# A change to a kernel

A Trainium2 kernel in raw Bass. Each change is traced through the code before it is run; then its result is given, and at the end why.

## The inputs

From the reference program:

~~~python
D_MODEL = 1024
BATCH = 1
SEQ = 256
DEPTH = 2
GRID_W = 64
CTX_LEN = 256
MLA_HEADS = 8
QK_NOPE = 64
QK_ROPE = 32
V_DIM = 64
Q_LORA = 256
KV_LORA = 128
Q_BLOCK = 128
ROPE_BASE = 10000.0
ATTN_SCALE = (QK_NOPE + QK_ROPE) ** -0.5
ATTN_W = MLA_HEADS * V_DIM
POOL_WINDOWS = (2, 4, 8, 16)
POOL_GROUPS = 4
POOL_W = D_MODEL // 2
POOL_GC = POOL_W // POOL_GROUPS
IN_W = Q_LORA + KV_LORA + QK_ROPE + POOL_W
IN_SPLITS = (Q_LORA, Q_LORA + KV_LORA, Q_LORA + KV_LORA + QK_ROPE)
MIX_W = ATTN_W + POOL_W
FNET_GROUPS = 4
FNET_GC = D_MODEL // FNET_GROUPS
D_FF_DENSE = 2816
N_EXPERTS = 8
TOP_K = 2
D_FF_EXPERT = 3584
N_EVEN = (DEPTH + 1) // 2
N_ODD = DEPTH // 2
EPS = 1e-6
kernel_name = "hybrid_mla_pool_fnet_moe_prefix_dit"
_drawn_inputs = setup_inputs
def setup_inputs(seed: int = 0) -> dict:
    key = jax.random.key(seed)
    ks = iter(jax.random.split(key, 32))
    D = D_MODEL
    HQ = MLA_HEADS * (QK_NOPE + QK_ROPE)
    HKV = MLA_HEADS * (QK_NOPE + V_DIM)
    def nrm(shape, scale):
        return jax.random.normal(next(ks), shape, jnp.float32) * scale
    return {
        "x": nrm((BATCH, SEQ, D), 1.0),
        "c": nrm((BATCH, D), 1.0),
        "ctx": nrm((BATCH, CTX_LEN, D), 1.0),
        "c_ctx": nrm((D,), 1.0),
        "ada_w": nrm((DEPTH, D, 6 * D), 0.5 * D ** -0.5),
        "ada_b": nrm((DEPTH, 6 * D), 0.02),
        "norm_mix_g": 1.0 + nrm((DEPTH, D), 0.02),
        "norm_ffn_g": 1.0 + nrm((DEPTH, D), 0.02),
        "mix_in_w": nrm((N_EVEN, D, IN_W), D ** -0.5),
        "cq_norm_g": 1.0 + nrm((N_EVEN, Q_LORA), 0.02),
        "ckv_norm_g": 1.0 + nrm((N_EVEN, KV_LORA), 0.02),
        "w_uq": nrm((N_EVEN, Q_LORA, HQ), Q_LORA ** -0.5),
        "w_ukv": nrm((N_EVEN, KV_LORA, HKV), KV_LORA ** -0.5),
        "pool_w": nrm((N_EVEN, POOL_GROUPS, POOL_GC, POOL_GC), POOL_GC ** -0.5),
        "pool_scale": 1.0 + nrm((N_EVEN, POOL_W), 0.02),
        "mix_out_w": nrm((N_EVEN, MIX_W, D), MIX_W ** -0.5),
        "ffn_w1": nrm((N_EVEN, D, D_FF_DENSE), D ** -0.5),
        "ffn_w3": nrm((N_EVEN, D, D_FF_DENSE), D ** -0.5),
        "ffn_w2": nrm((N_EVEN, D_FF_DENSE, D), D_FF_DENSE ** -0.5),
        "fnet_out_w": nrm((N_ODD, D, D), D ** -0.5),
        "router_w": nrm((N_ODD, D, N_EXPERTS), D ** -0.5),
        "moe_w1": nrm((N_ODD, N_EXPERTS, D, D_FF_EXPERT), D ** -0.5),
        "moe_w3": nrm((N_ODD, N_EXPERTS, D, D_FF_EXPERT), D ** -0.5),
        "moe_w2": nrm((N_ODD, N_EXPERTS, D_FF_EXPERT, D), D_FF_EXPERT ** -0.5),
        "final_g": 1.0 + nrm((D,), 0.02),
    }
def setup_inputs(seed=0):
    import zlib
    import numpy as np
    out = dict(_drawn_inputs(seed))
    spreads = {}
    factors = {'ctx': 4.238,
     'norm_mix_g': 6.921,
     'norm_ffn_g': 4.216,
     'cq_norm_g': 8.0,
     'ckv_norm_g': 8.0,
     'pool_scale': 6.458,
     'final_g': 2.851}
    for name, (base, spread) in spreads.items():
        noise = np.random.default_rng([zlib.crc32(name.encode()), seed]).standard_normal(out[name].shape)
        drawn = base * np.exp(spread * noise) if base else spread * noise
        out[name] = __import__('jax').numpy.asarray(drawn.astype(out[name].dtype))
    for name, factor in factors.items():
        out[name] = (out[name] * factor).astype(out[name].dtype)
    return out
~~~

## The kernel

This version passes the check below. Parts that the changes do not touch are left out, as marked.

~~~python
import math
from contextlib import ExitStack
import numpy as np
import concourse.bass as bass
from concourse import mybir
F32 = mybir.dt.float32
F32R = mybir.dt.float32r
I32 = mybir.dt.int32
ALU = mybir.AluOpType
ACT = mybir.ActivationFunctionType
AX_X = mybir.AxisListType.X
P = 128
D = 1024
KD = D // P
T = 256
TC = 256
TA = T + TC
GRID_W = 64
HEADS, NOPE, ROPE, VD = 8, 64, 32, 64
QK = NOPE + ROPE
Q_LORA, KV_LORA = 256, 128
# ... lines 22 to 27 stand in the diff
BLOCK = 4 * P
BLOCKS = F_EXPERT // BLOCK
SCALE = float(QK) ** -0.5
EPS = 1e-6
CAP = 96
QUAD = 32
TRIPLES = CAP // QUAD
GROUP = 4
MAX_ROUNDS = -(-T // CAP)
TABLE = EXPERTS * (MAX_ROUNDS + 1)
UNIT = KD * 512
UNIT_SLOTS = 3
PIECE = 2048
RING = 14 * PIECE
# ... lines 42 to 44 left out
SCRATCH = UNIT_SLOTS * UNIT
# ... lines 46 to 48 left out
MIXER_BUFFERS = {"mixin": 3, "mixout": 4, "fnet": 3}
# ... lines 50 to 61 left out
for _name, _n in (("ident", P), ("mean", P), ("before", P), ("rot", QK), ("iota8", EXPERTS),
                  ("slot_of", 2 * P), ("edge", NG * 2 * PAD), ("first_slot", MAX_ROUNDS + 1), ("eps", 1)):
# ... lines 64 to 71 left out
def expert_pieces():
    order = []
    for pair in range(3):
        order += [(w, 2 * pair + d, half) for half in range(2) for w in ("w1", "w3") for d in range(2)]
        if pair:
            order += [("w2", 2 * (pair - 1) + d, half) for d in range(2) for half in range(2)]
    order += [(w, 6, half) for half in range(2) for w in ("w1", "w3")]
    order += [("w2", 4 + d, half) for d in range(2) for half in range(2)]
    return order + [("w2", 6, half) for half in range(2)]
DENSE = dense_pieces()
EXPERT = expert_pieces()
assert BLOCKS == 7
# ... lines 84 to 96 left out
def constants():
    con = np.zeros((P, CONS), np.float32)
    def put(name, a):
        con[:a.shape[0], CON[name][0]:CON[name][1]] = a
    put("ident", np.eye(P))
    put("mean", np.full((P, P), 1.0 / D))
    put("before", np.triu(np.ones((P, P)), 1))
    rot = np.zeros((QK, QK))
    half = ROPE // 4
    for b in (NOPE, NOPE + ROPE // 2):
        for j in range(half):
            rot[b + half + j, b + j] = -1.0
            rot[b + j, b + half + j] = 1.0
    put("rot", rot)
    put("iota8", np.tile(np.arange(EXPERTS), (P, 1)))
    slots = np.concatenate([QUAD * g + np.arange(QUAD) for rows in Y_ROWS for g in rows])
    put("slot_of", np.tile(slots, (P, 1)))
    put("first_slot", np.tile(1.0 + CAP * np.arange(MAX_ROUNDS + 1), (P, 1)))
    put("eps", np.full((P, 1), EPS))
    t = np.arange(T)
    inv = (1.0 / (np.float32(10000.0) ** (np.arange(0, ROPE // 2, 2, dtype=np.float32) / np.float32(ROPE // 2))))
    inv = inv.astype(np.float32)
    angle = np.zeros((ROPE, T), np.float32)
    for b, position in ((0, t // GRID_W), (ROPE // 2, t % GRID_W)):
        a = inv[:, None] * position.astype(np.float32)[None, :]
        angle[b:b + half] = a
        angle[b + half:b + 2 * half] = a
    rope = np.concatenate([np.cos(angle), np.sin(angle)], axis=1).astype(np.float32)
    edge = np.ones((NG, 2, PAD))
    for g, w in enumerate(WINDOWS):
        count = np.clip(t - w // 2 + w, 0, T) - np.clip(t - w // 2, 0, T)
        edge[g] = w / np.stack([count[:PAD], count[-PAD:]])
# ... lines 129 to 135 stand in the diff
    dft = np.concatenate([chan, row], axis=1).astype(np.float32)
    return con, rope, dft
def build(nc, vec_d, con_d, rope_d, x_d, ctx_d, ada_d, mixa_d, mixb_d, attn_d, mixout_d, ffn_d,
          dft_d, fnet_d, router_d, moe_d, out_d):
    ctx = ExitStack()
    with ctx:
        def sb(name, cols, dt=F32):
            return ctx.enter_context(nc.sbuf_tensor(name, [P, cols], dt))
        def sem(name):
            return ctx.enter_context(nc.semaphore(name))
        ring_at = -(-nc.sbuf_base // 32) * 32
        ring = sb("ring", RING + 2 * PIECE)
        sb("split_end", 5 * PIECE)
        tail = nc.alloc_sbuf_tensor_at("tail", [P, 2816], F32, offset=ring_at + 4 * (RING + 11520))
        split = nc.alloc_sbuf_tensor_at("split", [P, 7 * PIECE], F32R, offset=ring_at + 4 * RING)
        xT = sb("xT", KD * T)
        con = sb("con", CONS)
        vec = sb("vec", VECS)
        ada = sb("ada", 2 * 96)
        moda = sb("moda", 5 * KD)
        rstd = sb("rstd", TA)
# ... lines 157 to 164 stand in the diff
            v = t[:, at:at + n]
            if len(dims) == 2:
                return v.rearrange("p (a b) -> p a b", a=dims[0])
            if len(dims) == 3:
                return v.rearrange("p (a b c) -> p a b c", a=dims[0], b=dims[1])
            return v
        def C(name):
            return con[:, CON[name][0]:CON[name][1]]
# ... lines 173 to 176 left out
        scratch = SCRATCH
# ... lines 178 to 188 left out
        pool0 = view(ring, scratch + 12288, NG, PADDED)
        pool_w = view(ring, scratch + 13376, NG, P)
        pool1 = view(ring, scratch + 4096, NG, PADDED)
        pool2 = view(ring, scratch + 4096 + NG * PADDED, NG, PADDED)
# ... lines 193 to 200 left out
        assert scratch + 16384 == RING
# ... lines 202 to 210 left out
        gate_e = view(moe, 0, TRIPLES, 2 * P)
        logits_e = moe[0:EXPERTS, 0:T]
        hiddenT = [view(moe, (n + 1) * TRIPLES * 2 * P, TRIPLES, 2 * P) for n in range(2)]
        assert TABLE == 32 and NG * PADDED == 1088
        slot_gate = small[:, 26:28]
        token_root = small[:, 240:242]
        dense_parts = split[:, 0:2 * SPLITS_DENSE * PIECE].rearrange(
            "p (q n w) -> p q n w", q=SPLITS_DENSE, n=2)
        high_d, low_d = dense_parts[:, :, 0, :], dense_parts[:, :, 1, :]
        h_parts = view(split, 4 * PIECE, 2, KD, T)
# ... lines 221 to 228 stand in the diff
        pick_group = view(split, 4 * PIECE + 2 * D + 2 * T, 2, GROUP * CAP)
        h_tok = [view(split, 2 * PIECE + n * 2 * D, 2, D) for n in range(2)]
        def plain(ap):
            return ap.bitcast(F32)
        vec_in, con_in, x_in, ctx_in = sem("vec_in"), sem("con_in"), sem("x_in"), sem("ctx_in")
        pool_in = sem("pool_in")
        attn_in, rope_in, router_in = sem("attn_in"), sem("rope_in"), sem("router_in")
# ... lines 236 to 266 left out
        spec_ready, spec_high, spec_low = sem("spec_ready"), sem("spec_high"), sem("spec_low")
        rows_high, rows_low = sem("rows_high"), sem("rows_low")
        four_ready, four_high, four_low = sem("four_ready"), sem("four_high"), sem("four_low")
# ... lines 270 to 285 left out
        def add(name, src, cols):
            first_unit.setdefault(name, len(units))
            units.append((src, cols))
        def add_ada(part):
            for u in range(4):
                add(f"ada{part}_{u}", ada_d[part // PARTS, 4 * (part % PARTS) + u], UNIT)
# ... lines 292 to 294 left out
        for part in (1, 2):
            add_ada(part)
        for n in range(2):
            add("mixout", mixout_d[n], KD * 512)
        for n in range(DENSE_UNITS):
            m = min(2, len(DENSE) - 2 * n)
            add(f"ffn{n}", ffn_d[n][:, 0:m * PIECE], m * PIECE)
        add("dft", dft_d, 4 * 512)
        for n in range(2):
            add("fnet", fnet_d[n], KD * 512)
# ... lines 305 to 311 left out
        def piece_view(n):
            u = first_unit[f"ffn{n // 2}"]
            return view(ring, unit_slot(u) * UNIT + (n % 2) * PIECE, PIECE)
        FOUR_SLOTS = (8, 12, 0, 4)
        assert unit_slot(len(units) - 1) == unit_slot(first_unit["fnet"] + 1)
# ... lines 317 to 325 left out
        EARLY = {first_unit["ffn8"]: ((1, 0),), first_unit["ffn10"]: ((3, 3),), first_unit["ffn16"]: ((4, 2), (4, 3)),
                 first_unit["fnet"] + 1: ((4, 1),)}
        HALVES_AFTER = {first_unit[f"ffn{n}"]: [h for h in (2 * n - 5, 2 * n - 4) if 0 <= h < HALVES] for n in range(2, DENSE_UNITS)}
        assert sum(len(hs) for hs in HALVES_AFTER.values()) == HALVES
        MIXER = {"mixin": [(first_unit[name], k, cols) for name, cols in (("mixa", 512), ("mixb", 416))
                           for k in range(0, KD, 2)]}
        for name in ("mixout", "fnet"):
            MIXER[name] = [(first_unit[name] + n, k, 512) for n in range(2) for k in range(0, KD, 2)]
        MIXER_AT = {"mixin": 8192, "mixout": 0, "fnet": 4096}
# ... lines 335 to 341 stand in the diff
            return view(ring, unit_slot(u) * UNIT + k * cols, 2 * cols)
        def mixer_part(m, n):
            _, _, cols, at = mixer_pieces[m]
            return view(split, at + 1024 * n, 2 * cols)
        def half_view(h):
            return view(ring, (10 + h % 2) * PIECE, 4, 512)
        dft_at = unit_slot(first_unit["dft"]) * UNIT
        dft_rows = view(ring, dft_at + 4 * GC, 2, 2, T)
        def landed(step, at):
            return view(ring, piece_slot(step, at) * PIECE, PIECE)
        def landed_all(step, count):
            return view(ring, piece_slot(step, 0) * PIECE, count, PIECE)
        MIX_BANKS, FFN_BANKS, FNET_BANKS = (0, 1, 4, 5), (4, 5, 6, 7), (4, 5, 6, 7)
        CHAN_BANKS, ROW_BANKS = (4, 5, 6, 7), (2, 3, 0, 1)
        RUNS = [(part, (0, 1, 2, 3), 6, 7) for part in range(PARTS)]
        SUM_BANKS = (2, 3, 2)
        RUN_OF = {(part, u): n for n, (part, us, _, _) in enumerate(RUNS) for u in us}
# ... lines 359 to 370 left out
        def _(sp):
            def unit_load(n):
                src, cols = units[n]
# ... lines 374 to 376 left out
                sp.dma_start(ring[:, s * UNIT:s * UNIT + cols], src).then_inc(unit_in[s], 16)
# ... lines 378 to 405 left out
            sp.dma_start(view(ring, scratch + 13376, NG * P), attn_d[:, 2560:]).then_inc(pool_in, 16)
# ... lines 407 to 488 left out
        def _(act):
# ... lines 490 to 497 left out
            def mixer_highs(name, lo=0, hi=None):
                for m in range(first_piece[name] + lo, first_piece[name] + (len(MIXER[name]) if hi is None else hi)):
                    if m - first_piece[name] >= MIXER_BUFFERS[name]:
                        act.wait_ge(mixer_used, m - MIXER_BUFFERS[name] + 1)
                    unit_wait(act, mixer_pieces[m][0])
                    nc.scalar.activation(mixer_part(m, 0), mixer_source(m), ACT.Copy).then_inc(mixer_high, 1)
# ... lines 504 to 508 left out
            def shifts(done, target, halves):
                for k in range(KD):
                    for n, (lo, shift) in enumerate(halves):
                        act.wait_ge(scaled, done + k * len(halves) + n + 1)
                        nc.scalar.activation(target[:, k, lo:lo + T], target[:, k, lo:lo + T], ACT.Identity,
                                             bias=shift(k)).then_inc(h_ready, 1)
            def adac(layer, part, k, who=0):
                at = 96 * layer + 2 * (KD * part + k) + who
# ... lines 517 to 521 left out
            for k in range(KD):
# ... lines 523 to 526 left out
                if k % 2:
                    mixer_highs("mixin", k // 2, k // 2 + 1)
            mixer_highs("mixin", 4, 7)
            act.wait_ge(pads_zero, 2)
            for n in range(2):
# ... lines 532 to 535 left out
                nc.scalar.activation(pool0[:, 2 * n:2 * n + 2, PAD:PAD + T],
                                     bank[1 + n][:, :].rearrange("p (a b) -> p a b", a=2), ACT.Copy).then_inc(mixa_taken, 1)
            mixer_highs("mixin", 7)
# ... lines 539 to 546 left out
            for n, (kind, p) in enumerate(PREP):
# ... lines 548 to 551 left out
                if kind == "q":
                    nc.scalar.activation(queries[0:QK, 2 * p:2 * p + 2, :],
                                         b[0:QK, :].rearrange("p (a b) -> p a b", a=2), ACT.Copy).then_inc(prep_act, 1)
                elif kind == "k":
                    nc.scalar.activation(keys[0:NOPE, 2 * p, :], b[0:NOPE, :], ACT.Copy)
                    nc.scalar.activation(keys[0:NOPE, 2 * p + 1, :], b[NOPE:P, :], ACT.Copy).then_inc(prep_act, 1)
                else:
                    if p == 0:
                        act.wait_ge(pooled, NG)
                    nc.scalar.activation(values[:, p, :], b[:, :], ACT.Copy).then_inc(prep_act, 1)
                if (kind, p) == ("q", 3):
                    act.wait_ge(kr_roped, 1)
                    for hd in range(HEADS):
                        nc.scalar.activation(keys[NOPE:QK, hd, :], krT[NOPE:QK, :], ACT.Copy).then_inc(kr_spread, 1)
            act.wait_ge(pooled, NG)
            def turn_probs(n):
# ... lines 568 to 571 left out
                nc.scalar.activation(probsT[:, hd % 2, :, q * P:(q + 1) * P],
                                     bank[3 + n % 2][:, :].rearrange("p (a b) -> p a b", a=4), ACT.Copy).then_inc(probsT_taken, 1)
# ... lines 574 to 583 left out
            mixer_highs("mixout", 0, MIXER_BUFFERS["mixout"])
            for g in range(NG):
                act.wait_ge(pool_ready, g // 2 + 1)
                nc.scalar.activation(mixed[0][:, NG + g, :], bank[3 + g // 2][:, (g % 2) * T:(g % 2) * T + T], ACT.Copy,
                                     scale=V("pool_scale")[:, g:g + 1]).then_inc(pool_high, 1)
            mixer_highs("mixout", MIXER_BUFFERS["mixout"])
            unit_wait(act, first_unit["ffn0"])
            act.wait_ge(mixer_used, first_piece["mixout"] + 5)
            nc.scalar.activation(high_d[:, 0, :], piece_view(0), ACT.Copy).then_inc(high_ready, 1)
# ... lines 593 to 605 left out
            for q in range(1, len(DENSE)):
# ... lines 607 to 610 left out
                nc.scalar.activation(high_d[:, q % SPLITS_DENSE, :], piece_view(q), ACT.Copy).then_inc(high_ready, 1)
# ... lines 612 to 618 left out
                if done >= 0 and DENSE[done][0] == "w3":
                    g = DENSE[done][1]
                    act.wait_ge(hidden_ready, g + 1)
                    if g >= 2:
                        act.wait_ge(used, DENSE.index(("w2", g - 2)) + 1)
                    nc.scalar.activation(hidden_parts[g % 2][:, 0], hidden_tmp, ACT.Copy).then_inc(hidden_high, 1)
            nc.scalar.activation(small[:, 242:243], C("eps"), ACT.Sqrt)
            squares(KD)
            root(2, per_token(2), token_root)
# ... lines 628 to 642 stand in the diff
            shifts(3 * KD, h, [(0, lambda k: adac(1, 3, k))])
            act.wait_ge(logits_ready, 1)
            nc.scalar.activation(logits_e, bank[4][0:EXPERTS, 0:T], ACT.Copy).then_inc(logits_taken, 1)
            for f in range(4):
                act.wait_ge(tok_ready, f + 1)
                nc.scalar.activation(h_tok[0][:, f // 2, (f % 2) * 512:(f % 2) * 512 + 512], bank[f][:, :], ACT.Copy).then_inc(tok_taken, 1)
            act.wait_ge(gap_ready, 1)
            nc.scalar.activation(small[:, 66:68], small[:, 64:66], ACT.Exp).then_inc(odds_ready, 1)
            def take_gathered(group):
                for k in range(0, KD, 2):
                    act.wait_ge(gathered, KD * group + (k + 1))
                    nc.scalar.activation(x_group[:, k, :], bank[5 + k % 3][:, 0:GROUP * CAP], ACT.Copy).then_inc(x_first, 1)
            def take_y(i, step):
                act.wait_ge(e_used, STEPS * i + step)
                for n in range(2):
                    nc.scalar.activation(y_parts[0][:, n * 512:(n + 1) * 512], bank[3 + n][:, :], ACT.Copy,
                                         scale=slot_gate[:, n:n + 1]).then_inc(y_high[n], 1)
            def gates(i, phase, first):
                n = P if phase == 3 else 2 * P
                act.wait_ge(e_used, STEPS * i + STEP_OF["up", phase, 1] + (first and phase == 0))
                for g in range(TRIPLES):
                    if not (first and phase == 0):
                        act.wait_ge(e_turned, PHASES * TRIPLES * i + TRIPLES * (phase - 1) + g + 1)
                    nc.scalar.activation(gate_e[:, g, 0:n], bank[g][:, 0:n], ACT.Silu).then_inc(e_gate, 1)
            def expert(i, first):
# ... lines 668 to 672 left out
                nc.scalar.activation(slot_gate, bank[6][:, 510:512], ACT.Copy)
                nc.scalar.activation(spread, bank[7][:, :].rearrange("p (a b) -> p a b", a=2), ACT.Copy).then_inc(spread_taken, 1)
# ... lines 675 to 690 left out
        def _(dve):
# ... lines 692 to 696 left out
            def rest(source, parts):
                return nc.vector.tensor_tensor(parts[1], source, plain(parts[0]), ALU.subtract)
            def mixer_lows(name, lo=0, hi=None):
                for m in range(first_piece[name] + lo, first_piece[name] + (len(MIXER[name]) if hi is None else hi)):
                    dve.wait_ge(mixer_high, m + 1)
                    nc.vector.tensor_tensor(mixer_part(m, 1), mixer_source(m), plain(mixer_part(m, 0)),
                                            ALU.subtract).then_inc(mixer_low, 1)
                    u = mixer_pieces[m][0]
                    if m + 1 == len(mixer_pieces) or mixer_pieces[m + 1][0] != u:
                        dve.wait_ge(mixer_low, m + 1)
                        dve.sem_inc(unit_free[unit_slot(u)], 1)
            def modulation(slot, name, lo, layer, part, who=0):
                at = 96 * layer + 2 * KD * part + who
# ... lines 710 to 719 left out
            def take_ada(run):
                dve.wait_ge(ada_ready, run + 1)
                part, us, _, b = RUNS[run]
                at, n = 96 * (part // PARTS) + 32 * (part % PARTS) + 8 * us[0], 8 * len(us)
# ... lines 724 to 772 left out
            def add_projected(name, banks, layer, part):
                for k in range(KD):
                    if name and k % 4 == 0:
                        dve.wait_ge(proj_ready, 2 * (name == "fnet") + k // 4 + 1)
# ... lines 777 to 783 left out
                    at = 96 * layer + 2 * (KD * part + k)
# ... lines 785 to 800 left out
            for k in range(KD):
# ... lines 802 to 806 left out
                rest(h_plain[:, k, :], [p[:, k, :] for p in h_in]).then_inc(in_low, 1)
                if k % 2:
                    mixer_lows("mixin", k // 2, k // 2 + 1)
            mixer_lows("mixin", 4)
# ... lines 811 to 826 left out
            def roped(target, turned, tmp, cols):
                r = slice(NOPE, QK)
                cos, sin = rope[r, 0, :], rope[r, 1, :]
                for c in range(cols):
                    last = nc.vector.tensor_tensor(tmp[r, c * T:(c + 1) * T], turned[r, c * T:(c + 1) * T], sin, ALU.mult)
                for c in range(cols):
                    last = nc.vector.tensor_tensor(target(c), target(c), cos, ALU.mult)
                link(last)
                for c in range(cols):
# ... lines 836 to 851 left out
            def attended(hd):
                dve.wait_ge(pv_ready, hd + 1)
                if hd == 0:
                    dve.wait_ge(pooled, NG)
# ... lines 856 to 858 left out
                rest(bank[5][lo:lo + VD, 0:T], parts).then_inc(pv_taken, 1)
# ... lines 860 to 879 left out
            for g in range(NG):
                dve.wait_ge(pool_high, 2 * (g // 2) + 2)
                nc.vector.scalar_tensor_tensor(out=mixed[1][:, NG + g, :], in0=bank[3 + g // 2][:, (g % 2) * T:(g % 2) * T + T],
                                               scalar=V("pool_scale")[:, g:g + 1], in1=plain(mixed[0][:, NG + g, :]),
                                               op0=ALU.mult, op1=ALU.subtract).then_inc(pool_taken, 1)
            mixer_lows("mixout")
# ... lines 886 to 916 left out
                    nc.vector.tensor_tensor(hidden_parts[g % 2][:, 1], hidden_tmp, plain(hidden_parts[g % 2][:, 0]),
                                            ALU.subtract).then_inc(hidden_low, 1)
                if 0 <= q - HALF_LAG < HALVES:
                    add_half(q - HALF_LAG)
                if q in (13, 21, 29):
                    take_sums((q - 13) // 8)
            add_projected(None, FFN_BANKS, 0, 5)
# ... lines 924 to 938 stand in the diff
            dve.wait_ge(logits_turned, 1)
            def cols(at, n):
                return small[:, at:at + n]
            def eights(at):
                return cols(at, 16).rearrange("p (a b) -> p a b", a=2)
            def one(at):
                return cols(at, 2).rearrange("p (a b) -> p a b", a=2)
# ... lines 946 to 963 left out
            nc.vector.tensor_tensor(cols(64, 2), top2[:, :, 0], top1[:, :, 0], ALU.subtract).then_inc(gap_ready, 1)
# ... lines 965 to 967 left out
            full, more = cols(200, 1), cols(201, MAX_ROUNDS - 1)
# ... lines 969 to 974 left out
            def gates():
# ... lines 976 to 986 left out
                for r in range(1, MAX_ROUNDS):
                    link(nc.vector.tensor_scalar(cols(200 + r, 1), full, CAP * r + 0.5, None, ALU.is_gt))
                link(nc.vector.tensor_reduce(cols(210, 1), more, AX_X, ALU.add))
                link(nc.vector.tensor_scalar(cols(211, 1), cols(210, 1), float(EXPERTS // GROUP), float(EXPERTS // GROUP),
                                             ALU.mult, ALU.add))
                link(nc.vector.tensor_scalar(cols(212, 1), cols(210, 1), 1.0, None, ALU.add))
                link(nc.vector.tensor_scalar(cols(213, 1), cols(210, 1), float(STEPS * EXPERTS), float(STEPS * EXPERTS - FOURS),
                                             ALU.mult, ALU.add))
                link(nc.vector.tensor_copy(loops[:, :], cols(211, 3)))
# ... lines 996 to 1008 left out
            def token_lows():
                for f in (0, 2, 1, 3):
                    dve.wait_ge(tok_taken, f + 1)
                    half = slice((f % 2) * 512, (f % 2) * 512 + 512)
                    nc.vector.tensor_tensor(h_tok[1][:, f // 2, half], bank[f][:, :], plain(h_tok[0][:, f // 2, half]),
# ... lines 1014 to 1018 left out
            def take_y(done):
                for n in range(2):
                    dve.wait_ge(y_high[n], done)
                    half = slice(n * 512, (n + 1) * 512)
                    nc.vector.scalar_tensor_tensor(out=y_parts[1][:, half], in0=bank[3 + n][:, :], scalar=slot_gate[:, n:n + 1],
                                                   in1=plain(y_parts[0][:, half]), op0=ALU.mult,
# ... lines 1025 to 1035 left out
            def hidden(i, phase):
                n = P if phase == 3 else 2 * P
                before = PHASES * TRIPLES * i + TRIPLES * phase
                for g in range(TRIPLES):
# ... lines 1040 to 1042 left out
                for g in range(TRIPLES):
# ... lines 1044 to 1086 left out
        def _(pe):
            mm = nc.tensor.matmul
            def unit(n, cols):
                s = unit_slot(n)
                return view(ring, s * UNIT, KD, cols)
            def ada_unit(part, u):
                n, run = first_unit[f"ada{part}_{u}"], RUN_OF[part, u]
# ... lines 1094 to 1097 left out
                for k in range(KD):
                    for j in range(4):
                        last = mm(bank[RUNS[run][2]][32 * j:32 * j + 32, u * P:(u + 1) * P], cond[:, k, :],
# ... lines 1101 to 1114 left out
            def keep_warm(n, b):
                for _ in range(n):
                    mm(bank[b][:, 0:T], C("ident"), con[:, 0:T], start=True, stop=True)
            def sum_up(u):
# ... lines 1119 to 1122 left out
                for j in range(4):
                    last = mm(bank[SUM_BANKS[r]][:, 4 * n + j:4 * n + j + 1], ada_sum[:, u % 2, j * P:(j + 1) * P],
# ... lines 1125 to 1129 left out
            def mean(stage, before, source, b, lo=0, hi=KD):
                for k in range(lo, hi):
                    pe.wait_ge(squared, before + k + 1)
                    for t in range(2):
                        last = mm(bank[b][:, t * P:(t + 1) * P], source[:, k, t * P:(t + 1) * P], C("mean"),
# ... lines 1135 to 1137 left out
            def spread_root(stage, b):
                pe.wait_ge(token_ready, stage)
                for t in range(2):
                    last = mm(bank[b][:, T + t * P:T + (t + 1) * P], token_root[:, t:t + 1].to_broadcast([P, P]), C("ident"),
                              start=(t == 0), stop=(t == 1), skip_group_check=True)
                last.then_inc(rstd_spread, 1)
            def project(name, source, banks, stage, before, b):
                for m in range(first_piece[name], first_piece[name] + len(MIXER[name])):
                    u, k0, cols, _ = mixer_pieces[m]
# ... lines 1147 to 1152 stand in the diff
                            if left == 1:
                                pe.wait_ge(mixer_low, m + 1)
                            for j in columns:
                                c = 4 * n + j
                                for k in range(2):
                                    last = mm(bank[banks[c // 2]][:, (c % 2) * T:(c % 2) * T + T],
                                              parts[left][:, k, j * P:(j + 1) * P], source[right][:, k0 + k, :],
                                              start=((left, right) == PRODUCTS[0] and k0 + k == 0 and c % 2 == 0),
                                              stop=((left, right) == PRODUCTS[-1] and k0 + k == KD - 1), skip_group_check=True)
                        if closing and columns[0] == 0:
# ... lines 1163 to 1170 left out
            for k in range(KD):
                last = mm(bank[0][:, :], C("mean"), square[:, k, :], start=(k == 0), stop=(k == KD - 1))
# ... lines 1173 to 1176 left out
            for m in range(len(MIXER["mixin"])):
                u, k0, cols, _ = mixer_pieces[m]
                parts = [mixer_part(m, part).rearrange("p (a b) -> p a b", a=2) for part in range(2)]
# ... lines 1180 to 1185 left out
                for left, right in PRODUCTS:
                    if left == 1:
                        pe.wait_ge(mixer_low, m + 1)
                    elif m < 4:
                        pe.wait_ge(in_low if right else in_high, k0 + 2)
                    for j, (out, lo, hi, n, opens) in enumerate(outs):
                        for k in range(2):
                            last = mm(out, parts[left][:, k, lo:hi], h_in[right][:, k0 + k, 0:n],
                                      start=((left, right) == PRODUCTS[0] and k0 + k == 0 and opens),
                                      stop=((left, right) == PRODUCTS[-1] and k0 + k == KD - 1), skip_group_check=True)
                        if m == 3 and j == 1 and (left, right) == PRODUCTS[-1]:
# ... lines 1197 to 1199 left out
            for k in range(2):
                last = mm(bank[0][:, 0:T], C("mean"), lora_sq[:, 0, k * T:(k + 1) * T], start=(k == 0), stop=(k == 1))
            last.then_inc(lora_mean, 1)
            pe.wait_ge(mixa_taken, 2)
            mm(bank[1][:, :], C("mean"), lora_sq[:, 1, :], start=True, stop=True).then_inc(lora_mean, 1)
# ... lines 1205 to 1208 left out
            for n, (kind, p) in enumerate(PREP):
# ... lines 1210 to 1212 left out
                if kind == "kr":
                    pe.wait_ge(lora_root, 1)
                    last = mm(b[0:QK, 0:T], C("rot")[0:QK, :], krT[0:QK, 0:T], start=True, stop=True)
                elif kind == "q":
# ... lines 1217 to 1219 left out
                    for j in range(2):
                        hd = 2 * p + j
                        for k in range(2):
                            last = mm(b[0:QK, j * T:(j + 1) * T], w_uq[:, k, hd * QK:(hd + 1) * QK], cqT[:, k, :],
                                      start=(k == 0), stop=(k == 1))
                elif kind == "k":
                    if p == 0:
                        pe.wait_ge(lora_ready, 3)
                    last = mm(b[:, :], w_ukv[:, 0, p * P:(p + 1) * P], ckvT, start=True, stop=True)
                elif kind == "rot":
                    pe.wait_ge(prep_act, p + 1)
                    last = mm(b[0:QK, :], C("rot")[0:QK, :], queries[0:QK, 2 * p:2 * p + 2, :], start=True, stop=True)
                else:
                    last = mm(b[:, :], ckvT[:, p * P:(p + 1) * P], w_ukv[:, 1, :], start=True, stop=True)
# ... lines 1234 to 1239 left out
            def turn(n):
# ... lines 1241 to 1247 left out
            def attend(hd):
# ... lines 1249 to 1252 left out
                for kt in range(4):
                    last = mm(bank[5][lo:lo + VD, 0:T], values[:, kt, hd * VD:(hd + 1) * VD], probsT[:, hd % 2, kt, :],
                              start=(kt == 0), stop=(kt == 3))
                last.then_inc(pv_ready, 1)
            for n, (hd, q) in enumerate(ITEMS):
                if n >= 3:
                    pe.wait_ge(exp_ready, n - 2)
                mm(bank[n % 3][:, :], queries[0:QK, hd, q * P:(q + 1) * P], keys[0:QK, hd, :],
                   start=True, stop=True).then_inc(scores_ready, 1)
                if n >= 2:
                    turn(n - 2)
# ... lines 1264 to 1271 left out
            for n in range(len(ITEMS) - 2, len(ITEMS)):
                turn(n)
            attend(HEADS - 2)
            attend(HEADS - 1)
            pe.wait_ge(pooled, NG)
            pe.wait_ge(pool_in, 16)
            pe.wait_ge(probsT_taken, len(ITEMS))
            for g, wnd in enumerate(WINDOWS):
                src = pool0[:, g, PAD:PAD + T]
                last = mm(bank[3 + g // 2][:, (g % 2) * T:(g % 2) * T + T], pool_w[:, g, :], src, start=True, stop=True)
                if g % 2:
                    last.then_inc(pool_ready, 1)
            pe.wait_ge(pool_taken, NG)
# ... lines 1285 to 1288 left out
            for q, (kind, g) in enumerate(DENSE):
# ... lines 1290 to 1297 left out
                if q == len(DENSE) - 1:
                    pe.wait_ge(low_ready, q + 1)
                    for pair in range(4):
                        for n, (w, right) in enumerate(((high, 0), (high, 1), (low, 0))):
                            w = w.rearrange("p (a b) -> p a b", a=2)
                            for j in range(2):
                                for k in (2 * pair, 2 * pair + 1):
                                    last = mm(bank[FFN_BANKS[pair]][:, (k % 2) * T:(k % 2) * T + T], w[:, j, k * P:(k + 1) * P],
                                              hidden_parts[g % 2][:, right, j, :], start=False,
# ... lines 1307 to 1312 left out
                for n, (w, right) in enumerate(parts):
                    if n == (1 if q == 0 else 2):
                        pe.wait_ge(low_ready, q + 1)
                    if kind == "w2":
                        w = w.rearrange("p (a b) -> p a b", a=2)
                        for j in range(2):
                            for k in range(KD):
                                last = mm(bank[FFN_BANKS[k // 2]][:, (k % 2) * T:(k % 2) * T + T], w[:, j, k * P:(k + 1) * P],
                                          hidden_parts[g % 2][:, right, j, :],
                                          start=(g == 0 and n == 0 and j == 0 and k % 2 == 0),
                                          stop=False, skip_group_check=True)
                    else:
                        w = w.rearrange("p (a b) -> p a b", a=KD)
                        for j in range(2):
                            for k in range(KD):
                                if q == 0 and n != 1 and j == 0:
                                    pe.wait_ge(h_low if right else h_high, k + 1)
                                last = mm(bank[kind == "w3"][:, j * T:(j + 1) * T],
                                          w[:, k, j * P:(j + 1) * P], h_parts[:, right, k, :],
# ... lines 1332 to 1334 left out
                u = (q - HALF_LAG - 2) // 2
                if q % 2 == HALF_LAG % 2 and 0 <= u < HALVES // 2:
                    sum_up(u)
            mean(2, 2 + KD, square_l, 2, 4)
            spread_root(2, 2)
            keep_warm(3, 3)
            u = first_unit["dft"]
            unit_wait(pe, u)
# ... lines 1343 to 1373 stand in the diff
            pe.wait_ge(router_in, 16)
            for k in range(KD):
                pe.wait_ge(h_ready, KD + k + 1)
                last = mm(bank[4][0:EXPERTS, 0:T], router[:, k, :], h[:, k, :], start=(k == 0), stop=(k == KD - 1))
            last.then_inc(logits_ready, 1)
            pe.wait_ge(logits_taken, 1)
            for t in range(2):
# ... lines 1381 to 1393 left out
            mm(bank[5][:, 0:16], C("before"), mask, start=True, stop=False)
            mm(bank[5][:, 8:16], C("mean"), all0, start=False, stop=True).then_inc(rank_ready, 1)
            mm(bank[4][:, 0:8], C("mean"), all0, start=True, stop=False)
            mm(bank[4][:, 0:8], C("mean"), all1, start=False, stop=True).then_inc(counts_ready, 1)
            def gather(group):
                pe.wait_ge(group_picked, group + 1)
                for k in range(KD):
# ... lines 1401 to 1403 left out
                    for n in range(2):
                        if isinstance(group, int) and n == 1 and k % 4 == 0:
                            pe.wait_ge(tok_low, k // 2 + 2)
                        for t in range(2):
                            last = mm(bank[5 + k % 3][:, 0:GROUP * CAP], h_tok[n][:, t, k * P:(k + 1) * P], pick_group[:, t, :],
                                      start=(n == 0 and t == 0), stop=(n == 1 and t == 1))
                    last.then_inc(gathered, 1)
            def combine(done, pair):
                pe.wait_ge(y_low[pair // 2], done)
                for k in (2 * pair, 2 * pair + 1):
                    for n in range(2):
                        last = mm(bank[5 + pair % 3][:, (k % 2) * T:(k % 2) * T + T],
# ... lines 1416 to 1419 left out
            def up(i, j, phase, half, first):
                step = STEP_OF["up", phase, half] + (first and phase == 0)
# ... lines 1422 to 1425 left out
                for k in range(4):
                    for g in range(TRIPLES):
                        if half == 0 and k == 0 and not (first and phase == 0):
                            pe.wait_ge(e_hidden, PHASES * TRIPLES * i + TRIPLES * (phase - 1) + g + 1)
                        for c in range(4):
                            last = mm(bank[g][c * QUAD:(c + 1) * QUAD, 0:count * P],
                                      x_group[:, 4 * half + k, j * CAP + g * QUAD:j * CAP + (g + 1) * QUAD], source[:, :, k, :, c, :],
                                      start=(half == 0 and k == 0), stop=(half == 1 and k == 3), skip_group_check=True)
                last.then_inc(e_used, 1)
            def down(phase, turned, i, step):
                pe.wait_ge(e_turned, turned)
                for at in range(2 if phase == 3 else 4):
                    landed_wait(i, step, at)
                    source = landed(step, at).rearrange("p (j n) -> p j n", j=2)
                    for m, (j, n, g, c, opens) in enumerate(DOWN):
                        blk = 2 * at + j
                        last = mm(bank[3 + n][c * QUAD:(c + 1) * QUAD, :],
# ... lines 1443 to 1447 left out
            def spreads(i):
                pe.wait_ge(pick_ready, i + 1)
                for n in range(2):
                    for t in range(2):
                        mm(bank[6][:, 510 + n:511 + n], pick[:, n, t, :], gate_at[:, t, bass.ds(i, 1)],
# ... lines 1453 to 1457 left out
            def expert(i, j, first, group):
# ... lines 1459 to 1466 left out
                if not first:
                    down(3, PHASES * TRIPLES * i, i, STEP_LAST)
# ... lines 1469 to 1479 left out
                down(0, PHASES * TRIPLES * i + 3, i, STEP_OF["down", 0])
# ... lines 1481 to 1486 left out
                down(1, PHASES * TRIPLES * i + 6, i, STEP_OF["down", 1])
                up(i, j, 3, 0, first)
                up(i, j, 3, 1, first)
                down(2, PHASES * TRIPLES * i + 9, i, STEP_OF["down", 2])
# ... lines 1491 to 1504 left out
            down(3, PHASES * TRIPLES * turns, turns, 0)
# ... lines 1506 to 1514 left out
def kernel(**inputs):
    import concourse.bacc as _bacc
    from concourse.bass_utils import run_bass_kernel_spmd as _run
    a = {k: np.asarray(v) for k, v in inputs.items()}
    def chunks(v):
        return v.reshape(-1, P).T
    def rows(w, cols):
        return w.reshape(KD, P, -1, cols).transpose(2, 1, 0, 3).reshape(-1, P, KD * cols)
    def dense(w1, w3, w2):
        of = {"w1": rows(w1, PAIR), "w3": rows(w3, PAIR),
              "w2": w2.reshape(GROUPS, 2, P, D).transpose(0, 2, 1, 3).reshape(GROUPS, P, PIECE)}
        pieces = [of[w][g] for w, g in DENSE] + [np.zeros((P, PIECE), np.float32)] * (len(DENSE) % 2)
        return np.stack(pieces).reshape(DENSE_UNITS, 2, P, PIECE).transpose(0, 2, 1, 3).reshape(DENSE_UNITS, P, UNIT)
    def expert(w1, w3, w2):
        of = {"w1": w1.reshape(2, 4, P, BLOCKS, BLOCK).transpose(3, 0, 2, 1, 4).reshape(BLOCKS, 2, P, PIECE),
              "w3": w3.reshape(2, 4, P, BLOCKS, BLOCK).transpose(3, 0, 2, 1, 4).reshape(BLOCKS, 2, P, PIECE),
              "w2": w2.reshape(BLOCKS, 2, 2, P, D).transpose(0, 1, 3, 2, 4).reshape(BLOCKS, 2, P, PIECE)}
        return np.stack([of[w][b, n] for w, b, n in EXPERT])
    con, rope, dft = constants()
    vec = np.concatenate([
# ... lines 1535 to 1537 left out
        np.stack([chunks(a["c"][0]), chunks(a["c_ctx"])], axis=2).reshape(P, 2 * KD)], axis=1)
    w_in = a["mix_in_w"][0]
    low = Q_LORA + KV_LORA + ROPE
    ukv = a["w_ukv"][0].reshape(KV_LORA, HEADS, 2, VD).transpose(0, 2, 1, 3).reshape(KV_LORA, -1)
    attn = np.concatenate([
        a["w_uq"][0].reshape(2, P, -1).transpose(1, 0, 2).reshape(P, -1), ukv,
        a["pool_w"][0].transpose(1, 0, 2).reshape(P, -1)], axis=1)
    arrays = {
        "vec": vec, "con": con, "rope": rope,
        "x": a["x"][0].T.reshape(KD, P, T).transpose(1, 0, 2).reshape(P, -1),
        "ctx": a["ctx"][0].T.reshape(KD, P, TC).transpose(1, 0, 2),
        "ada": np.stack([rows(a["ada_w"][i], 512) for i in range(2)]),
# ... lines 1550 to 1567 left out
~~~

## The check

Each version is built for the chip and then run in the instruction-level simulator with its race detector on. The run must end, and the outputs must be finite and agree with the reference within bounds. A version can fail by a data race, a semaphore race, a deadlock, NaN or inf, wrong values, a read of memory that it has not written, or a refusal by the build. The simulator fills memory that was never written with NaN and refuses most reads of bytes that still belong to an earlier tile.

## Change 1, to the kernel above

~~~diff
--- before.py
+++ after.py
@@ -22,6 +22,7 @@
 WINDOWS = (2, 4, 8, 16)
 NG = 4
 GC = D // NG
+HALF_GC = GC // 2 + 1
 F_DENSE, F_EXPERT, EXPERTS = 2816, 3584, 8
 PAIR = 2 * P
 GROUPS = F_DENSE // PAIR
@@ -129,7 +130,10 @@
     put("edge", np.tile(edge.reshape(1, -1), (P, 1)))
     c = np.arange(GC)
     a = 2.0 * np.pi * ((c[:, None] * c[None, :]) % GC) / GC
-    chan = np.concatenate([np.cos(a), np.sin(a)], axis=1).reshape(2, P, 2 * GC).transpose(1, 0, 2).reshape(P, -1)
+    half = np.concatenate([np.cos(a)[:, 0:HALF_GC], np.sin(a)[:, 0:HALF_GC]], axis=1)
+    chan = np.zeros((GC, 2 * GC))
+    chan[:, 0:2 * HALF_GC] = half
+    chan = chan.reshape(2, P, 2 * GC).transpose(1, 0, 2).reshape(P, -1)
     a = 2.0 * np.pi * ((t[:, None] * t[None, :]) % T) / T
     norm = 1.0 / math.sqrt(T * GC)
     row = np.stack([np.cos(a) * norm, -np.sin(a) * norm]).reshape(2, 2, P, T).transpose(2, 0, 1, 3).reshape(P, -1)
@@ -157,8 +161,12 @@
         small = sb("small", 244)
         loops = sb("loops", 3, I32)
         condp = sb("condp", KD * 32)
+        work_at = -(-nc.sbuf_base // 32) * 32
         work = sb("work", 3520)
+        rows_r = nc.alloc_sbuf_tensor_at("rows_r", [P, 2 * 4 * (T + 1)], F32R, offset=work_at)
+        moe_at = -(-nc.sbuf_base // 32) * 32
         moe = sb("moe", 3 * TRIPLES * 2 * P)
+        spec_r = nc.alloc_sbuf_tensor_at("spec_r", [P, 4 * 2 * GC], F32R, offset=moe_at)
         bank = [ctx.enter_context(nc.psum_tensor(f"bank{b}", [P, 512], F32)) for b in range(8)]
         def view(t, at, *dims):
             n = int(np.prod(dims))
@@ -221,8 +229,11 @@
         hidden_parts = [view(split, 6 * PIECE + n * 2 * 2 * T, 2, 2, T) for n in range(2)]
         h_in = [view(split, n * 4096, KD, TA) for n in range(2)]
         mixed = [view(split, 8192 + n * KD * T, KD, T) for n in range(2)]
-        spectrum = [view(split, n * 4096, 2, NG, 2 * GC) for n in range(2)]
-        rows_parts = [view(split, 8192 + n * 4 * T, 2, 2, T) for n in range(2)]
+        assert 4 * 2 * GC <= 3 * TRIPLES * 2 * P and 8 * (T + 1) <= 3328
+        spec_split, spec_moe = view(split, 0, 12, 2, GC), view(spec_r, 0, 4, 2, GC)
+        spectrum = [[spec_split[:, q, :, :], spec_split[:, 8 + q, :, :] if q < 4 else spec_moe[:, q - 4, :, :]] for q in range(2 * NG)]
+        half_of = [bank[b][:, 0:2 * HALF_GC].rearrange("p (a b) -> p a b", a=2) for b in range(4, 8)]
+        rows_parts = [view(rows_r, n * 4 * (T + 1), 2, 2, T + 1) for n in range(2)]
         fourier = [view(split, 10240 + n * KD * T, KD, T) for n in range(2)]
         y_parts = [view(split, 4 * PIECE + n * D, D) for n in range(2)]
         spread = view(split, 4 * PIECE + 2 * D, 2, T)
@@ -335,7 +346,7 @@
         mixer_pieces, first_piece = [], {}
         for name, pieces in MIXER.items():
             first_piece[name] = len(mixer_pieces)
-            mixer_pieces += [(u, k, cols, MIXER_AT[name] + 2048 * (n % MIXER_BUFFERS[name]))
+            mixer_pieces += [(u, k, cols, MIXER_AT[name] + 2048 * ((n + (name == "fnet")) % MIXER_BUFFERS[name]))
                              for n, (u, k, cols) in enumerate(pieces)]
         def mixer_source(m):
             u, k, cols, _ = mixer_pieces[m]
@@ -628,15 +639,19 @@
             act.wait_ge(ada_taken, 4)
             shifts(2 * KD, h, [(0, lambda k: adac(1, 0, k))])
             unit_wait(act, first_unit["dft"])
-            nc.scalar.activation(rows_parts[0], dft_rows, ACT.Copy).then_inc(rows_high, 1)
+            nc.scalar.activation(rows_parts[0][:, :, :, 0:T], dft_rows, ACT.Copy)
+            nc.scalar.activation(rows_parts[0][:, :, :, T:T + 1], dft_rows[:, :, :, 0:1], ACT.Copy).then_inc(rows_high, 1)
             for f in range(8):
                 act.wait_ge(spec_ready, f + 1)
-                nc.scalar.activation(spectrum[0][:, f // NG, f % NG, :], bank[CHAN_BANKS[f % 4]][:, :], ACT.Copy).then_inc(spec_high, 1)
+                halves, into = half_of[f % 4], spectrum[f][0]
+                nc.scalar.activation(into[:, :, 0:P], halves[:, :, 0:P], ACT.Copy)
+                nc.scalar.activation(into[:, :, P:GC], halves[:, :, 1:HALF_GC][:, :, ::-1], ACT.Copy).then_inc(spec_high, 1)
+            mixer_highs("fnet", 0, 2)
             for f in range(4):
                 act.wait_ge(four_ready, f + 1)
                 nc.scalar.activation(fourier[0][:, 2 * f:2 * f + 2, :],
                                      bank[ROW_BANKS[f]][:, :].rearrange("p (a b) -> p a b", a=2), ACT.Copy).then_inc(four_high, 1)
-            mixer_highs("fnet")
+            mixer_highs("fnet", 2)
             squares(2 * KD)
             root(3, per_token(0), token_root)
             act.wait_ge(ada_taken, 5)
@@ -924,15 +939,19 @@
             reciprocal(2)
             scale(x, h, 3, 2)
             dve.wait_ge(rows_high, 1)
-            rest(dft_rows, rows_parts).then_inc(rows_low, 1)
+            rest(dft_rows, [p[:, :, :, 0:T] for p in rows_parts])
+            rest(dft_rows[:, :, :, 0:1], [p[:, :, :, T:T + 1] for p in rows_parts]).then_inc(rows_low, 1)
             for f in range(8):
                 dve.wait_ge(spec_high, f + 1)
-                rest(bank[CHAN_BANKS[f % 4]][:, :], [p[:, f // NG, f % NG, :] for p in spectrum]).then_inc(spec_low, 1)
+                halves, into = half_of[f % 4], spectrum[f]
+                rest(halves[:, :, 0:P], [p[:, :, 0:P] for p in into])
+                rest(halves[:, :, 1:HALF_GC][:, :, ::-1], [p[:, :, P:GC] for p in into]).then_inc(spec_low, 1)
+            mixer_lows("fnet", 0, 2)
             for f in range(4):
                 dve.wait_ge(four_high, f + 1)
                 rest(bank[ROW_BANKS[f]][:, :].rearrange("p (a b) -> p a b", a=2),
                      [p[:, 2 * f:2 * f + 2, :] for p in fourier]).then_inc(four_low, 1)
-            mixer_lows("fnet")
+            mixer_lows("fnet", 2)
             add_projected("fnet", FNET_BANKS, 1, 2)
             reciprocal(3)
             scale(x, h, 4, 0)
@@ -1147,6 +1166,8 @@
                     n = u - first_unit[name]
                     parts = [mixer_part(m, part).rearrange("p (a b) -> p a b", a=2) for part in range(2)]
                     pe.wait_ge(mixer_high, m + 1)
+                    if name == "fnet" and n == 0:
+                        pe.wait_ge(four_low, k0 // 2 + 1)
                     closing = k0 == KD - 2
                     for columns in ((0, 1), (2, 3)) if closing else ((0, 1, 2, 3),):
                         for left, right in PRODUCTS:
@@ -1343,31 +1364,32 @@
             chan = view(ring, unit_slot(u) * UNIT, 2, 2 * GC)
             pe.wait_ge(mean_ready, 3)
             for f in range(8):
-                t, g = f // NG, f % NG
+                g, t = f // 2, f % 2
                 if f >= 4:
                     pe.wait_ge(spec_low, f - 3)
-                else:
+                if t == 0:
                     pe.wait_ge(h_ready, 2 * g + 2)
                 for k in range(2):
-                    last = mm(bank[CHAN_BANKS[f % 4]][:, :], h[:, 2 * g + k, t * P:(t + 1) * P], chan[:, k, :],
-                              start=(k == 0), stop=(k == 1))
+                    last = mm(bank[CHAN_BANKS[f % 4]][:, 0:2 * HALF_GC], h[:, 2 * g + k, t * P:(t + 1) * P],
+                              chan[:, k, 0:2 * HALF_GC], start=(k == 0), stop=(k == 1))
                 last.then_inc(spec_ready, 1)
-            pe.wait_ge(spec_low, 8)
             pe.wait_ge(rows_low, 1)
             pe.sem_inc(unit_free[unit_slot(u)], 1)
             for c in range(KD):
                 n = 0
+                g, mirrored = c // 2, c % 2
+                if not mirrored:
+                    pe.wait_ge(spec_low, 2 * g + 2)
                 for part in range(2):
                     for t in range(2):
-                        at = part * GC + (c % 2) * P
                         for left, right in PRODUCTS:
-                            last = mm(bank[ROW_BANKS[c // 2]][:, (c % 2) * T:(c % 2) * T + T],
-                                      spectrum[left][:, t, c // 2, at:at + P], rows_parts[right][:, part, t, :],
+                            columns, turn = spectrum[2 * g + t][left][:, part, mirrored * P:mirrored * P + P], rows_parts[right][:, part, t, :]
+                            turn = turn[:, 1:T + 1][:, ::-1] if mirrored and part else turn[:, 0:T]
+                            last = mm(bank[ROW_BANKS[g]][:, mirrored * T:mirrored * T + T], columns, turn,
                                       start=(n == 0), stop=(n == 11))
                             n += 1
-                if c % 2:
+                if mirrored:
                     last.then_inc(four_ready, 1)
-            pe.wait_ge(four_low, 4)
             project("fnet", fourier, FNET_BANKS, 3, 2 + 2 * KD, 0)
             spread_root(3, 0)
             keep_warm(4, 7)
~~~

### Trace

1. Hunks in order.
 - `HALF_GC` = 129.
 - `chan` keeps cosine columns 0..128 and sine columns 0..128 in columns 0..257 of 512. The rest is zero and the shape is unchanged.
 - `rows_r` aliases `work` with 2056 columns. `spec_r` aliases `moe` with 2048 columns. Both are F32R.
 - `spectrum` becomes eight pairs, in `split` 0..6143 and `spec_r`. `rows_parts` moves to `rows_r` with row pitch 257.
 - The fnet mixer buffers rotate by one.
 - ACT and DVE copy each half bank twice, the second time reversed. Fnet mixer pieces 0 and 1 are split before the fourier copies.
 - `project` gains waits on `four_low`.
 - The PE loop runs in (g, t) order, the row products use mirrored operands, and `pe.wait_ge(spec_low, 8)` and `pe.wait_ge(four_low, 4)` go.

2. Is the mirroring right? `into[:, :, P:GC]` takes half columns 128, 127, ..., 1, so position 128+i holds column 128-i = 256-(128+i). Cosine is even, so it is exact. Sine has the wrong sign there. For part 1 `turn[:, 1:T+1][:, ::-1]` gives columns 256, 255, ..., 1, and column T-j of -sin equals +sin(j). The two sign changes cancel. Column T is a copy of column 0, and `T:T + 1` is written by both ACT and DVE. For part 0, `turn[:, 0:T]` is used unreversed, as cosine needs. Values agree.

3. Operands. `half_of` covers 258 fp32 columns, inside a 512-column bank. The second `rest` has one PSUM tensor (`halves`) and one SBUF tensor (`plain(parts[0])`), and an SBUF output. Reversed reads have step -1, with every address a multiple of 4 bytes. The Trainium skill's page on PSUM limits VectorE to one PSUM tensor input, which holds. The moving operand reversed in SBUF has 256 elements within its 257-column row. The Trainium skill does not say that this step is refused.

4. Spectrum storage. q=0..7 highs occupy `split` 0..4095, q=0..3 lows 4096..6143, q=4..7 lows `spec_r` 0..2047, and `moe` has 3*3*256 = 2304. f=0 writes `spectrum[0]`, f=3 `spectrum[3]`, f=7 `spectrum[7]` with its low in `spec_moe[3]`. The reader uses `spectrum[2 * g + t]`, the same index as f. Visible users of `moe` come later (`logits_e`, `gate_e`, `hiddenT`). Lines 202 to 210 are left out, so other names in it cannot be checked. The same holds for `work`: 2056 columns are within the asserted 3328, but its tenants at this time are in left-out lines.

5. Mixer buffers. n=0 goes to 4096+2048 = 6144, n=1 to 8192, n=2 to 4096, n=3 to 6144. Pieces 0 and 1 avoid 0..6143 and fourier at 10240. Old dense parts and `h_parts` there were last read by PE before the channel products, and ACT has passed `spec_ready` 8 by then. Piece 2 overwrites the lows at 4096..6143, after ACT waited `four_ready` 4, hence after all row products completed. Piece 3 waits for piece 0 through `mixer_used`. The rotation is what makes the early split safe.

6. Channel products. f=0 waits `h_ready` 2, f=1 nothing more, f=2 waits 4. f=4 waits `spec_low` 1 for bank 4 and `h_ready` 6. f=7 waits `spec_low` 4 for bank 7. The shifts on ACT all precede the copies, so nothing circular arises. The DVE copy of f follows ACT's copy through `spec_high`, so the two do not meet in a bank.

7. Row products. c=0 waits `spec_low` 2, c=2 waits 4, c=4 waits 6, c=6 waits 8. Mirrored c uses the same pair. `rows_low` 1 was awaited before. Bank 2 held the token root, read by DVE before `rest(dft_rows...)`, so `rows_low` covers it. Bank 3 had the sums that DVE's `take_sums` read before `rest(dft_rows...)` too, and after them `keep_warm` on PE.

8. Does `project` start too early? With n == 0 and k0=0 it waits `four_low` 1 (chunks 0, 1), with k0=6 `four_low` 4. It writes banks 4..7, last read by the spectrum copies, and c=6 waited `spec_low` 8. ACT and DVE issue pieces 0 and 1, then the four fourier copies, then pieces 2 to 7. PE had issued all row products before `project`, so `four_ready` can reach 4. No cycle appears.

9. The release of the dft unit. Before, the order was `pe.wait_ge(spec_low, 8)`, `pe.wait_ge(rows_low, 1)`, `pe.sem_inc(unit_free[unit_slot(u)], 1)`. What did the first wait give besides the spectrum? `spec_low` 8 follows `spec_high` 8, which follows `spec_ready` 8, the completion of f=7's last matmul. So the release proved that `chan` was no longer being read.

10. In the new version the last such proof is `pe.wait_ge(spec_low, f - 3)` at f=7, value 4, which covers only f=0..3. After f=7's matmuls the queue has `pe.wait_ge(rows_low, 1)`. DVE issues that before any spectrum work, so it has long been true. Then comes `pe.sem_inc`. The Trainium skill's page on PSUM states that a standalone semaphore operation is run by the sequencer, which waits for earlier instructions only to be dispatched. The increment may therefore fire while f=7, and in principle f=4 to f=6, still read `chan[:, k, 0:2 * HALF_GC]`. No `then_inc` on those matmuls feeds the release.

11. Does another line close it? `mixer_lows` has `dve.wait_ge(mixer_low, m + 1)` directly before its own `dve.sem_inc(unit_free...)`, so the code handles a bare increment as carrying no completion. The new `spec_low` waits in the c loop come after the release. The consumer of this release is SP, refilling the slot with an expert piece. `chan` occupies the first 1024 columns of the slot. SP's waits stand in left-out lines, and one of them could add a later condition. Printed code shows only `unit_free` as the gate.

12. Weighing. The arithmetic, the new aliases, the buffer rotation and the wait counts hold where printed. The one opened order is the read of `chan` by the last channel matmuls against the DMA refill, since the removed `spec_low` 8 wait also protected the release. The forecast is a data race in SBUF on the ring slot of the dft unit. The uncertainty is SP's unseen waits and whether anything else delays the refill.

Verdict before the run: it fails with a data race (chance of passing: 30 in 100).

### Result

The version passed the check. It also gave the right result on a Trainium2 chip.

## Why change 1 passed

A near version read memory that it had not written, or went out of bounds:

~~~text
RuntimeError: Attempt to read data for sbuf tensor ring (id: 6) accessed memory that's potentially conflicting with
  - spec_r_50 (line 154, 
~~~

From that version to this one (the hunks that bear on the fault; 3 others are left out):

~~~diff
--- before.py
+++ after.py
@@ -152,5 +152,4 @@
         sb("split_end", 5 * PIECE)
         tail = nc.alloc_sbuf_tensor_at("tail", [P, 2816], F32, offset=ring_at + 4 * (RING + 11520))
-        spec_r = nc.alloc_sbuf_tensor_at("spec_r", [P, 2 * PIECE], F32R, offset=ring_at + 4 * (SCRATCH + 6 * PIECE))
         split = nc.alloc_sbuf_tensor_at("split", [P, 7 * PIECE], F32R, offset=ring_at + 4 * RING)
         xT = sb("xT", KD * T)
@@ -166,5 +165,7 @@
         work = sb("work", 3520)
         rows_r = nc.alloc_sbuf_tensor_at("rows_r", [P, 2 * 4 * (T + 1)], F32R, offset=work_at)
+        moe_at = -(-nc.sbuf_base // 32) * 32
         moe = sb("moe", 3 * TRIPLES * 2 * P)
+        spec_r = nc.alloc_sbuf_tensor_at("spec_r", [P, 4 * 2 * GC], F32R, offset=moe_at)
         bank = [ctx.enter_context(nc.psum_tensor(f"bank{b}", [P, 512], F32)) for b in range(8)]
         def view(t, at, *dims):
@@ -229,5 +230,7 @@
         h_in = [view(split, n * 4096, KD, TA) for n in range(2)]
         mixed = [view(split, 8192 + n * KD * T, KD, T) for n in range(2)]
-        spectrum = [view(t, 0, 2 * NG, 2, GC) for t in (split, spec_r)]
+        assert 4 * 2 * GC <= 3 * TRIPLES * 2 * P and 8 * (T + 1) <= 3328
+        spec_split, spec_moe = view(split, 0, 12, 2, GC), view(spec_r, 0, 4, 2, GC)
+        spectrum = [[spec_split[:, q, :, :], spec_split[:, 8 + q, :, :] if q < 4 else spec_moe[:, q - 4, :, :]] for q in range(2 * NG)]
         half_of = [bank[b][:, 0:2 * HALF_GC].rearrange("p (a b) -> p a b", a=2) for b in range(4, 8)]
         rows_parts = [view(rows_r, n * 4 * (T + 1), 2, 2, T + 1) for n in range(2)]
@@ -344,5 +347,5 @@
         for name, pieces in MIXER.items():
             first_piece[name] = len(mixer_pieces)
-            mixer_pieces += [(u, k, cols, MIXER_AT[name] + 2048 * (n % MIXER_BUFFERS[name]))
+            mixer_pieces += [(u, k, cols, MIXER_AT[name] + 2048 * ((n + (name == "fnet")) % MIXER_BUFFERS[name]))
                              for n, (u, k, cols) in enumerate(pieces)]
         def mixer_source(m):
~~~

The change needs 4096 low-part columns beside the 4096 high-part columns of the spectrum. The near version put them all in `spec_r` at `ring_at + 4 * (SCRATCH + 6 * PIECE)`: ring columns 24576 to 28671, the last two pieces of `RING`. The message says a read of `ring` met bytes that conflict with `spec_r`. The read is likely of an expert piece landed there; the message as printed does not name it.

This version moves four lows (2048 columns) to `split` columns 4096 to 6143. The other four go to `spec_r` at `moe_at`, inside the 2304 columns of `moe`; `assert 4 * 2 * GC <= 3 * TRIPLES * 2 * P` keeps the size right. The printed users of `moe`, `logits_e` and the expert gates, come after the row products.

The lows in `split` would meet fnet piece 0, formerly at 4096 and now split before the fourier copies. `(n + (name == "fnet")) % MIXER_BUFFERS[name]` puts it at 6144 and piece 2 at 4096. ACT reaches piece 2 only after `four_ready` 4, when all row products are complete. The rule that decides is the message's: the simulator refuses most reads through `ring` of bytes that still belong to another tensor.

The trace in hindsight. Step 12 went wrong; steps 9 and 10 are right about the lost proof. Step 11 stated that the consumer of `pe.sem_inc(unit_free[unit_slot(u)], 1)` was an expert piece, and it allowed that unseen waits might hold the load back. Step 12 turned that unproved load into the forecast of a race. The printed lines show no such load. The `add` order shows that no later unit load refills the dft slot, so the finding needed the waits that SP passes before it loads an expert piece there, which no step had established.

The observation itself stands. The removed `spec_low` 8 wait proved that f=7 was complete before the release, and the PSUM page says that a sequencer increment is no completion signal. No printed line replaces that proof. The clean runs show no race on the paths that they executed and do not by themselves prove the order on a chip.

Steps 4 and 5 did reach the places that matter: room in `moe`, and the rotated buffers. Step 12 gave them less weight than the unproved refill.

To carry over. When a change moves a temporary into memory aliased with a streamed ring or split buffers, list each later writer and reader of those columns. Before calling a weakened release a race, identify the load it admits and everything that load waits for.
